# A change to a kernel

A Trainium2 kernel in Tile. Each change is traced through the code before it is run; then its result is given, and at the end why.

## The inputs

From the reference program:

~~~python
D_MODEL = 1024
BATCH = 1
SEQ = 256
DEPTH = 1
PLE_DIM = 256
N_DIFF_HEADS = 8
DIFF_HEAD_DIM = 64
DIFF_V_DIM = 2 * DIFF_HEAD_DIM
N_RET_HEADS = 4
RET_KEY_DIM = 128
RET_VAL_DIM = 2 * RET_KEY_DIM
D_FF = 4 * D_MODEL
Q_BLOCK = 128
RET_CHUNK = 128
EPS = 1e-6
DIFF_QK_W = N_DIFF_HEADS * 2 * DIFF_HEAD_DIM
DIFF_V_W = N_DIFF_HEADS * DIFF_V_DIM
RET_QK_W = N_RET_HEADS * RET_KEY_DIM
RET_V_W = N_RET_HEADS * RET_VAL_DIM
IN_SPLITS = (DIFF_QK_W, DIFF_QK_W, DIFF_V_W,
             RET_QK_W, RET_QK_W, RET_V_W, RET_V_W,
             D_MODEL, D_MODEL)
D_IN = sum(IN_SPLITS)
D_MIX = D_MODEL
MLA_HEADS = 8
MLA_NOPE = 64
MLA_ROPE = 32
MLA_V = 64
MLA_Q_RANK = 384
MLA_KV_RANK = 256
ROPE_BASE = 10000.0
MOBA_HEADS = 8
MOBA_HEAD_DIM = 64
MOBA_BLOCK = 256
MOBA_TOPK = 3
D_FF_2 = 2816
FFN_RES = 0.5
NEG_INF = -1e30
IN_SPLITS_2 = (MLA_Q_RANK, MLA_KV_RANK, MLA_ROPE,
             MOBA_HEADS * MOBA_HEAD_DIM, MOBA_HEADS * MOBA_HEAD_DIM, MOBA_HEADS * MOBA_HEAD_DIM)
def setup_inputs(seed=0):
    out = dict(first_inputs(seed))
    for name, value in second_inputs(seed + 1).items():
        if name != "x":
            out[name + "_2"] = value
    return out
def setup_inputs(seed=0):
    import zlib
    import numpy as np
    out = dict(_drawn_inputs(seed))
    spreads = {}
    factors = {'g_mix': 2.747,
     'lam_k1': 4.012,
     'lam_q2': 4.191,
     'g_diff_sub': 6.138,
     'g_ret_sub': 8.0,
     'g_mlp': 3.106,
     'g_ple': 200.0,
     'ffn1_norm_2': 6.52,
     'mix_norm_2': 6.453,
     'mla_q_norm_2': 8.0,
     'mla_kv_norm_2': 8.0,
     'ffn2_norm_2': 7.572,
     'final_norm_2': 20.45}
    for name, (base, spread) in spreads.items():
        noise = np.random.default_rng([zlib.crc32(name.encode()), seed]).standard_normal(out[name].shape)
        drawn = base * np.exp(spread * noise) if base else spread * noise
        out[name] = __import__('jax').numpy.asarray(drawn.astype(out[name].dtype))
    for name, factor in factors.items():
        out[name] = (out[name] * factor).astype(out[name].dtype)
    return out
~~~

## The kernel

This version passes the check below. Parts that the changes do not touch are left out, as marked.

~~~python
import math
from collections import deque
from contextlib import ExitStack
import numpy as np
import concourse.bacc as bacc
import concourse.bass as bass
import concourse.tile as tile
from concourse import mybir
from concourse.bass_utils import run_bass_kernel_spmd
F32 = mybir.dt.float32
F32R = mybir.dt.float32r
I32 = mybir.dt.int32
AF = mybir.ActivationFunctionType
OP = mybir.AluOpType
AX = mybir.AxisListType
S = 256
D = 1024
EPS = 1e-6
BIG = 1e32
LAM_INIT = 0.8 - 0.6 * math.exp(0.0)
SLOPES = [2.0 ** -(h + 1) for h in range(8)]
MLA_SCALE = 96.0 ** -0.5
RET_SCALE = 128.0 ** -0.5
N_RAW = 3
N_HL = 5
N_R = 12
L_PLE = 2
L_MIX = 3
L_FFN = 3
N_WARM = 6
N_L = 4
N_P = 2
N_F = 10
class Pair:
    def __init__(self, hi, lo):
        self.hi, self.lo = hi, lo
class Banks:
    def __init__(self, ps, name):
        self.tiles = [ps.tile([128, 512], F32, name=f"{name}_{b}") for b in range(2)]
    def __getitem__(self, key):
        return self.tiles[key[1]][(key[0],) + key[2:]]
class Net:
    def __init__(self, nc, tc, ctx, I, out):
        self.nc, self.tc, self.I, self.out = nc, tc, I, out
        self.sb = ctx.enter_context(tc.tile_pool(name="sb", bufs=1))
        self.tmp = ctx.enter_context(tc.tile_pool(name="tmp", bufs=2))
        self.ps = ctx.enter_context(tc.tile_pool(name="ps", bufs=1, space=bass.MemoryType.PSUM))
        ctx.enter_context(tc.manual_schedule())
        self.raw = [self.sb.tile([128, 2048], F32, name=f"raw{i}") for i in range(N_RAW)]
        self.wh = [self.sb.tile([128, 1024], F32R, name=f"wh{i}") for i in range(N_HL)]
        self.wl = [self.sb.tile([128, 1024], F32R, name=f"wl{i}") for i in range(N_HL)]
        self.rfree = deque(self.sb.tile([128, 1024], F32R, name=f"r{i}") for i in range(N_R))
        self.ffree = deque(self.sb.tile([128, 1024], F32, name=f"f{i}") for i in range(N_F))
        self.G = [Banks(self.ps, f"g{i}") for i in range(2)]
        self.B01 = Banks(self.ps, "b01")
        self.B2 = self.ps.tile([128, 512], F32, name="b2")
        self.B3 = self.ps.tile([128, 512], F32, name="b3")
        self.ng = 0
        self.nsmall = 0
        self.pieces = []
        self.units = []
        self.queue = deque()
        self.active = []
        self.wait = 0
        self.held = set()
        self.Lfree = deque(self.sb.tile([128, 2, 384], F32, name=f"L{i}") for i in range(N_L))
        self.pfree = deque(self.sb.tile([128, 2, 384], F32, name=f"pT{i}") for i in range(N_P))
    def R(self):
        self.minr = min(getattr(self, "minr", 99), len(self.rfree) - 1)
        return self.rfree.popleft()
    def Fs(self):
        self.minf = min(getattr(self, "minf", 99), len(self.ffree) - 1)
        return self.ffree.popleft()
    def freeR(self, *ts):
        self.rfree.extend(ts)
    def freeF(self, *ts):
        self.ffree.extend(ts)
    def small(self, n, dt=F32):
        self.nsmall += 1
        return self.sb.tile([128, n], dt, name=f"sm{self.nsmall}")
    def few(self, n, dt=F32):
        return self.tmp.tile([128, 8], dt, name="few", tag="few", bufs=96)[:, :n]
    def pair(self, n):
        hs = [self.R() for _ in range((n + 3) // 4)]
        ls = [self.R() for _ in range((n + 3) // 4)]
        p = Pair([hs[t // 4][:, t % 4 * 256:t % 4 * 256 + 256] for t in range(n)],
                 [ls[t // 4][:, t % 4 * 256:t % 4 * 256 + 256] for t in range(n)])
        p.slots = hs + ls
        p.hs, p.ls = hs, ls
        return p
    def mm(self, out, a, b, start, stop):
        self.nc.tensor.matmul(out, a, b, start=start, stop=stop, skip_group_check=True)
    def mm3(self, out, ah, al, bh, bl, start, stop):
        self.mm(out, ah, bh, start, False)
        self.mm(out, ah, bl, False, False)
        self.mm(out, al, bh, False, stop)
    def tr(self, out, a, n=128):
        self.nc.tensor.transpose(out, a, self.ident[:n, :n])
    def act(self, out, a, f=AF.Copy, **k):
        self.nc.scalar.activation(out, a, f, **k)
    def tt(self, out, a, b, op):
        self.nc.vector.tensor_tensor(out, a, b, op=op)
    def ts(self, out, a, s1, s2, op0, op1=None):
        if op1 is None:
            self.nc.vector.tensor_scalar(out, a, s1, None, op0=op0)
        else:
            self.nc.vector.tensor_scalar(out, a, s1, s2, op0=op0, op1=op1)
    def stt(self, out, a, s, b, op0, op1):
        self.nc.vector.scalar_tensor_tensor(out, a, s, b, op0=op0, op1=op1)
    def sub_hi(self, lo, z, hi):
        self.tt(lo, z, hi.bitcast(F32), OP.subtract)
    def rsqrt(self, ms, n, out=None):
# ... lines 113 to 117 left out
        if n <= 2:
            t = [self.few(1) for _ in range(n)]
            for i in range(3):
                for c in range(n):
                    k = slice(c, c + 1)
                    self.stt(t[c], y[:, k], y[:, k], h[:, k], OP.mult, OP.mult)
                for c in range(n):
                    k = slice(c, c + 1)
                    o = out if i == 2 and out is not None else y
                    self.stt(o[:, k], t[c], 1.5, y[:, k], OP.add, OP.mult)
# ... lines 128 to 135 left out
    def piece(self, parts, units):
        p = len(self.pieces)
        self.pieces.append(parts)
        for i, (off, size, u) in enumerate(units):
            u["piece"], u["off"], u["size"] = p, off, size
            u["last"] = i == len(units) - 1
            self.units.append(u)
    def dma_piece(self, p, part=None):
        if p >= len(self.pieces):
            return
        raw = self.raw[p % N_RAW]
        for src, off, a, pitch, c0, n in self.pieces[p]:
            dst = raw[:, off:off + a * pitch].rearrange("p (a b) -> p a b", b=pitch)[:, :, c0:c0 + n]
            k = slice(0, a) if part is None else slice(part * (a // 2), (part + 1) * (a // 2))
            self.nc.sync.dma_start(dst[:, k, :], src[:, k, :])
    def wsrc(self, j):
        u = self.units[j]
        n = u["size"]
        return (self.raw[u["piece"] % N_RAW][:, u["off"]:u["off"] + n],
                self.wh[j % N_HL][:, :n], self.wl[j % N_HL][:, :n])
    def split_hi(self, upto):
        while self.nhi <= min(upto, len(self.units) - 1):
            src, hi, _ = self.wsrc(self.nhi)
            self.act(hi, src)
            self.nhi += 1
    def split_lo(self, upto):
        while self.nlo <= min(upto, len(self.units) - 1):
            src, hi, lo = self.wsrc(self.nlo)
            self.sub_hi(lo, src, hi)
            u = self.units[self.nlo]
            if u["last"]:
                self.dma_piece(u["piece"] + N_RAW)
            self.nlo += 1
    @staticmethod
    def wap(w, r0, nk, c0, n):
        return w[r0:r0 + 128 * nk, c0:c0 + n].rearrange("(k p) n -> p k n", p=128)
    def unit(self, pe, pre=None, post=None):
        return {"pe": pe, "pre": pre, "post": post}
    def run_units(self):
        held = deque()
        for i, u in enumerate(self.units):
            self.at = i
# ... lines 178 to 186 left out
            if u["post"]:
                held.append(u["post"])
            while held and (self.xstat or not getattr(held[0], "scaled", False)):
                held.popleft()()
    def launch(self, gen, gap=1, when=None):
        self.queue.append((gen, gap, when, self.at + 2))
    def step(self):
        for g in list(self.active):
            try:
                next(g)
            except StopIteration:
                self.active.remove(g)
        self.wait -= 1
        while self.queue and self.wait <= 0:
# ... lines 201 to 207 left out
    def now(self, gen):
        self.active.append(gen)
    def want(self, *banks):
        while self.held & set(banks):
            yield
    def get(self, free):
        while not free:
            yield
        return free.popleft()
    def drain(self, cond):
        n = 0
        while not cond():
            self.at += 1
            self.step()
            n += 1
            assert n < 200, "tasks do not end"
        self.drained = getattr(self, "drained", 0) + n
    def ws_pe(self, outs, act, kts, first, last, n=512):
        def pe(hi, lo):
            js, ts = range(len(kts)), range(n // 128)
            for j, t in ([(j, t) for t in ts for j in js] if last else [(j, t) for j in js for t in ts]):
                c = slice(j * n + t * 128, j * n + t * 128 + 128)
                a, kt = act(), kts[j]
                self.mm3(outs()[t], hi[:, c], lo[:, c], a.hi[kt], a.lo[kt],
                         first and j == 0 and t % 2 == 0, last and j == len(kts) - 1)
        return pe
    def as_pe(self, outs, act, kts, n, first, last, blocks=(0, 1)):
        def pe(hi, lo):
            a = act()
            for j, kt in enumerate(kts):
                for b in blocks:
                    t = slice(b * 128, b * 128 + 128)
                    c = slice(j * n, j * n + n)
                    o = outs()[b]
                    self.mm(o, a.hi[kt][:, t], hi[:, c], first and j == 0, False)
                    self.mm(o, a.hi[kt][:, t], lo[:, c], False, False)
                    self.mm(o, a.lo[kt][:, t], hi[:, c], False, last and j == len(kts) - 1)
        return pe
    def gemm(self, w, act, c0, kind, post, kts=range(8), r0=0, pre=None, n=512, scaled=False, per=None, halves=False):
        kts = list(kts)
        st = {}
        def begin():
            if pre:
                pre()
            st["g"] = self.G[self.ng % 2]
            self.ng += 1
        def outs():
            g = st["g"]
            if kind == "ws":
                return [g[:, t // 2, t % 2 * 256:t % 2 * 256 + 256] for t in range(4)]
            return [g[:, b, :n] for b in range(2)]
        def end():
            post(st["g"])
# ... lines 261 to 263 left out
                def outs2(h=h):
                    return [st["g"][:, h, t * 256:t * 256 + 256] for t in range(2)]
                def end2(h=h):
                    post(st["g"], h)
# ... lines 268 to 290 left out
    def prologue(self):
        nc, sb, I = self.nc, self.sb, self.I
        x = I["x"]
        xt = [self.Fs(), self.Fs()]
        def load_x(h):
            for b in range(2):
                c = slice(h * 512, h * 512 + 512)
                nc.sync.dma_start(xt[b][:, c], x[0, b * 128:b * 128 + 128, c])
# ... lines 299 to 302 left out
        rows0 = sb.tile([8, 128], F32, name="rows0")
        rows = sb.tile([62, 128], F32, name="rows")
        def load_gain(name, n, dst):
            nc.sync.dma_start(dst, bass.AP(tensor=I[name].tensor, offset=I[name].offset, ap=[[128, n], [1, 128]]))
# ... lines 307 to 322 left out
        self.ones = sb.tile([128, 128], F32, name="ones")
        nc.gpsimd.memset(self.ones, 1.0)
        self.ident = sb.tile([128, 128], F32, name="ident")
# ... lines 326 to 328 left out
        self.g = sb.tile([128, 70], F32, name="gains")
        self.rb = sb.tile([128, 256], F32, name="rb")
        self.rb1 = sb.tile([128, 256], F32, name="rb1")
        self.diag = sb.tile([128, 2, 128], F32, name="diag")
        self.acc = [sb.tile([128, 256], F32, name=f"acc{i}") for i in range(2)]
# ... lines 334 to 339 left out
        def warm(n):
            for _ in range(n):
                self.mm(self.G[0][:, 0, 0:128], self.ones, self.ones, True, True)
        def transposes(ts):
            for t in ts:
                for b in range(2):
                    self.tr(banks[t][:, b * 128:b * 128 + 128], xt[b][:, t * 128:t * 128 + 128])
# ... lines 347 to 390 left out
    def gc(self, name):
        r0 = self.gcol[name][0]
        return lambda t: self.g[:, r0 + t:r0 + t + 1]
    def rest_of_prologue(self):
        nc, sb, I = self.nc, self.sb, self.I
        s1, s2 = self.Fs(), self.Fs()
        self.dm = sb.tile([128, 384], F32, name="dm")
# ... lines 398 to 406 left out
        self.pt = sb.tile([128, 2, 256], F32, name="p_tok")
# ... lines 408 to 433 left out
        self.decay = sb.tile([128, 4, 384], F32, name="decay")
# ... lines 435 to 438 left out
    def positions(self):
# ... lines 440 to 443 left out
        P = self.I["positions_2"]
# ... lines 445 to 474 left out
        self.CC = sb.tile([128, 2, 32], F32, name="rope_cos")
        self.SS = sb.tile([128, 2, 32], F32, name="rope_sin")
# ... lines 477 to 484 left out
    def causal(self, t, fill):
        for c in (slice(0, 128), slice(256, 384)):
            self.nc.gpsimd.affine_select(t[:, c], t[:, c], pattern=[[-1, 128]], compare_op=OP.is_ge, fill=fill,
                                         base=0, channel_multiplier=1)
    def make_diag(self, r=None):
        r = self.r if r is None else r
        for b in range(2):
            self.ts(self.diag[:, b, :], self.ident, r[:, b:b + 1], None, OP.mult)
    def bcast(self, rb):
        self.mm(self.B3[:, 256:512], self.ones, self.diag.rearrange("p a b -> p (a b)"), True, True)
        self.act(rb, self.B3[:, 256:512])
    def mean_sq(self, a, o):
        for b in range(2):
            self.mm(o[:, b:b + 1], a[:, b * 128:b * 128 + 128], self.mean_col, True, True)
    def squares(self, ts, weighted=False):
        sq, n = self.Fs(), len(ts)
        c = ts[0] % 4 * 256
# ... lines 502 to 517 left out
    def add_up(self, a, cs):
        for i, c in enumerate(cs[1:]):
            self.nc.gpsimd.tensor_tensor(a, a if i else cs[0], c, op=OP.add)
    def chain(self, ts, weighted=False, late=2):
        yield from self.squares(ts, weighted)
        if ts[-1] < 7:
            return
        for _ in range(late):
# ... lines 526 to 555 left out
    def xtile(self, t):
        return self.xT[t // 4][:, t % 4 * 256:t % 4 * 256 + 256]
# ... lines 558 to 571 left out
    def group_tiles(c, h=None):
        return range(4 * c, 4 * c + 4) if h is None else range(4 * c + 2 * h, 4 * c + 2 * h + 2)
    def drop_x(self):
        if self.xn.slots:
            self.freeR(*self.xn.slots)
            self.xn.slots = []
    def lo_x(self, t, g):
        self.stt(self.nx.lo[t], self.xtile(t), g(t), self.nx.hi[t].bitcast(F32), OP.mult, OP.subtract)
    def rb2(self, rb=None):
        rb = self.rb if rb is None else rb
        return rb[:, None, :].to_broadcast([128, 2, 256])
    @staticmethod
    def v2(ap):
        return ap.rearrange("p (a b) -> p a b", b=256)
    def split2(self, zs, hi, lo):
        for _ in self.split2_later(zs, hi, lo):
            pass
    def split2_later(self, zs, hi, lo):
        cs = [slice(0, 512), slice(512, 1024)]
        for z, c in zip(zs, cs):
            self.act(hi[:, c], z)
        yield
        for z, c in zip(zs, cs):
            self.sub_hi(lo[:, c], z, hi[:, c])
    def ev_rows(self, g, scale=None):
        f = self.Fs()
        for b in range(2):
            z = self.v2(f[:, b * 512:b * 512 + 512])
            if scale is None:
                self.tt(z, self.v2(g[:, b]), self.rb2(), OP.mult)
            else:
                self.stt(z, self.v2(g[:, b]), scale, self.rb2(), OP.mult, OP.mult)
        return f
    def ev_tok(self, g, f=AF.Copy):
        s = self.Fs()
        for b in range(2):
            self.act(s[:, b * 512:b * 512 + 512], g[:, b], f, scale=self.r[:, b:b + 1])
        return s
    def block1_mix(self):
        w = self.I["w_in"][0]
        X = lambda: self.xn
        self.qa, self.ka, self.va = {}, {}, {}
        def qk(dst, key, c0, scale=None):
            def post(g):
                dst[key] = self.ev_rows(g, scale)
            self.gemm(w, X, c0, "ws", post, scaled=True)
        def vv(dst, key, c0, after=None):
            def post(g):
                dst[key] = self.ev_tok(g)
                if after:
                    after()
            self.gemm(w, X, c0, "as", post, scaled=True)
        self.dn = [0, 0]
        self.dss = [self.small(8), self.small(8)]
        self.dY = [None, None]
        self.dfin = [False, False]
        self.ret = {}
        self.rn = 0
        self.rss = self.small(8)
        self.rY = {}
        self.rg = {}
        self.rfin = False
        self.gate = {}
        def heads(i):
            def go():
                self.dY[i] = self.Fs()
                if i == 0:
                    self.ya, self.yr = self.pair(8), self.pair(8)
                for l in range(4):
                    self.launch(self.diff_head(i, l), 3)
                self.launch(self.diff_norm(i), 1, lambda: self.dn[i] == 4)
            return go
# ... lines 644 to 649 left out
        def rets():
            for c in range(2):
                self.rY[c] = self.Fs()
            for h in range(4):
                self.launch(self.ret_head(h), 2)
            self.launch(self.ret_norm(), 1, lambda: self.rn == 4 and len(self.rg) == 2)
        vv(self.ret, "v1", 4608, rets)
        def gr(c):
            def post(g):
                self.rg[c] = self.ev_tok(g, AF.Silu)
            self.gemm(w, X, 5120 + 512 * c, "as", post)
# ... lines 661 to 664 left out
        vv(self.va, 1, 2560, heads(1))
        def gate(key, c0, drop=False):
            def sigmoid(f):
                self.act(f, f, AF.Sigmoid)
                yield
            def post(g):
                self.gate[key] = self.ev_rows(g)
                self.now(sigmoid(self.gate[key]))
                if drop:
                    self.drop_x()
            self.gemm(w, X, c0, "ws", post)
# ... lines 676 to 680 left out
        def post_r(c):
            def post(g):
                f = self.gate["r", c]
                for b in range(2):
                    s = slice(b * 512, b * 512 + 512)
                    self.tt(f[:, s], f[:, s], g[:, b], OP.mult)
            return post
        def post_a(c):
            def post(g):
                f, a = self.gate["r", c], self.gate["a", c]
                hi, lo = self.mix.hs[c], self.mix.ls[c]
                for b in range(2):
                    s = slice(b * 512, b * 512 + 512)
                    self.tt(a[:, s], a[:, s], g[:, b], OP.mult)
                    self.tt(a[:, s], a[:, s], f[:, s], OP.add)
                self.split2([a[:, 0:512], a[:, 512:1024]], hi, lo)
                self.freeF(f, a)
                if c == 1:
                    self.freeR(*self.ya.slots, *self.yr.slots)
            return post
        def need(cond):
            return lambda: self.drain(cond)
        for c in range(2):
            self.gemm(self.I["w_branch_ret"][0], yr, 512 * c, "ws", post_r(c), pre=need(lambda: self.rfin))
        def need_a():
            self.drain(lambda: self.dfin[0] and self.dfin[1])
            if not hasattr(self, "mix"):
                self.mix = self.pair(8)
        for c in range(2):
            self.gemm(self.I["w_branch_diff"][0], ya, 512 * c, "ws", post_a(c), pre=need_a)
        def post_o(c):
            def post(g, h=None):
                def add(t):
                    i = t % 4
                    self.tt(self.xtile(t), self.xtile(t), g[:, i // 2, i % 2 * 256:i % 2 * 256 + 256], OP.add)
                ts = self.group_tiles(c, h)
                self.new_x(ts, add, self.gc("g_mlp"))
                if ts[-1] == 7:
                    self.freeR(*self.mix.slots)
                self.now(self.chain(ts))
            return post
        for c in range(2):
            self.gemm(self.I["w_out"][0], lambda: self.mix, 512 * c, "ws", post_o(c), halves=c == 1)
    def scores(self, q, k):
        for e in range(2):
            self.mm(self.B01[:, e, 0:128], q[e][:, 0:128], k[e][:, 0:128], True, True)
        for e in range(2):
            self.mm(self.B01[:, e, 128:384], q[e][:, 128:256], k[e], True, True)
    def softmax(self, logits, L):
        logits(L)
        nm, s, rs = self.few(4), self.few(4), self.few(4)
        for b, c in ((0, slice(0, 128)), (1, slice(128, 384))):
            self.nc.vector.tensor_reduce(nm[:, 2 * b:2 * b + 2], L[:, :, c], axis=AX.X, op=OP.max, negate=True)
        yield
        for b, c in ((0, slice(0, 128)), (1, slice(128, 384))):
            for e in range(2):
                i = 2 * b + e
                self.act(L[:, e, c], L[:, e, c], AF.Exp, bias=nm[:, i:i + 1], accum_out=s[:, i:i + 1])
        yield
        self.nc.vector.reciprocal(rs, s)
        return rs
    def probsT(self, ps, src, dst):
        for i in range(3):
            self.tr(ps[:, i * 128:i * 128 + 128], src[:, i * 128:i * 128 + 128])
        self.act(dst, ps[:, 0:384])
    def values(self, o, n, pT, v):
        for qb, ks in ((0, (0,)), (1, (0, 1))):
            for kb in ks:
                t = slice(qb * 128, qb * 128 + 128) if kb == 0 else slice(256, 384)
                self.mm(o[:, qb * n:qb * n + n], pT[:, t], v(kb), kb == 0, kb == qb)
    def diff_head(self, i, l):
        h = 4 * i + l
        c = slice(l * 256, l * 256 + 256)
        rows = (slice(0, 64), slice(64, 128))
        L = yield from self.get(self.Lfree)
        yield from self.want("B01")
        self.scores([self.qa[i][r, c] for r in rows], [self.ka[i][r, c] for r in rows])
        def logits(L):
            for e in range(2):
                self.stt(L[:, e], self.dm, -SLOPES[h], self.B01[:, e, 0:384], OP.mult, OP.add)
        rs = yield from self.softmax(logits, L)
        rl = self.few(2)
        self.ts(rl, rs[:, 1::2], self.lam[:, 0:1], None, OP.mult)
        for b, cc in ((0, slice(0, 128)), (1, slice(128, 384))):
            self.ts(L[:, 1, cc], L[:, 1, cc], rl[:, b:b + 1], None, OP.mult)
            self.stt(L[:, 0, cc], L[:, 0, cc], rs[:, 2 * b:2 * b + 1], L[:, 1, cc], OP.mult, OP.subtract)
        yield
        yield
        pT = yield from self.get(self.pfree)
        yield from self.want("B2")
        self.probsT(self.B2, L[:, 0], pT[:, 0])
        self.Lfree.append(L)
        yield
        yield from self.want("B3")
        o = self.B3[:, 0:256]
        self.values(o, 128, pT[:, 0], lambda kb: self.va[i][:, kb * 512 + l * 128:kb * 512 + l * 128 + 128])
        self.pfree.append(pT)
        Y = self.dY[i][:, c]
        self.act(Y, o)
        junk = self.tmp.tile([128, 256], F32, name="jk", tag="jk", bufs=1)
        for b in range(2):
            bs = slice(b * 128, b * 128 + 128)
            self.act(junk[:, bs], Y[:, bs], AF.Square, accum_out=self.dss[i][:, 2 * l + b:2 * l + b + 1])
        self.dn[i] += 1
    def split_rows(self, o, g, hi, lo):
        for a, gc, h in zip(o, g, hi):
            self.act(h, a, scale=gc)
        yield
        for a, gc, h, l in zip(o, g, hi, lo):
            self.stt(l, a, gc, h.bitcast(F32), OP.mult, OP.subtract)
    def diff_norm(self, i):
        self.freeF(self.qa[i], self.ka[i], self.va[i])
        ms = self.few(8)
        self.ts(ms, self.dss[i], 1.0 / 128, EPS, OP.mult, OP.add)
        r = self.rsqrt(ms, 8, self.dss[i])
        yield
        Y = self.dY[i]
        for l in range(4):
            for b in range(2):
                s = Y[:, l * 256 + b * 128:l * 256 + b * 128 + 128]
                self.ts(s, s, r[:, 2 * l + b:2 * l + b + 1], None, OP.mult)
        yield
        yield
        for p in range(2):
            yield from self.want("B2")
            self.held.add("B2")
            for l in (2 * p, 2 * p + 1):
                for b in range(2):
                    self.tr(self.B2[:, l % 2 * 256 + b * 128:l % 2 * 256 + b * 128 + 128],
                            Y[:, l * 256 + b * 128:l * 256 + b * 128 + 128])
            t = 4 * i + 2 * p
            yield from self.split_rows([self.B2[:, 0:256], self.B2[:, 256:512]], [self.gd[:, 0:1]] * 2,
                                       self.ya.hi[t:t + 2], self.ya.lo[t:t + 2])
            self.held.remove("B2")
            yield
        self.freeF(Y)
        self.dfin[i] = True
    def ret_head(self, h):
        c = slice(h * 256, h * 256 + 256)
        q, k = self.ret["q"][:, c], self.ret["k"][:, c]
        p = self.B2
        pT = yield from self.get(self.pfree)
        yield from self.want("B2")
        self.mm(p[:, 0:256], k[:, 0:128], q, True, True)
        self.mm(p[:, 256:384], k[:, 128:256], q[:, 128:256], True, True)
        self.stt(pT[:, 0], p[:, 0:384], RET_SCALE, self.decay[:, h, :], OP.mult, OP.mult)
        yield
        yield
        yield from self.want("B3")
        o = self.B3
        v = self.ret[f"v{h // 2}"]
        self.values(o, 256, pT[:, 0], lambda kb: v[:, kb * 512 + h % 2 * 256:kb * 512 + h % 2 * 256 + 256])
        self.pfree.append(pT)
        Y = self.rY[h // 2][:, h % 2 * 512:h % 2 * 512 + 512]
        self.act(Y, o)
        junk = self.tmp.tile([128, 256], F32, name="jk", tag="jk", bufs=1)
        for b in range(2):
            self.act(junk, Y[:, b * 256:b * 256 + 256], AF.Square, accum_out=self.rss[:, 2 * h + b:2 * h + b + 1])
        self.rn += 1
    def ret_norm(self):
        self.freeF(*self.ret.values())
        ms = self.few(8)
        self.ts(ms, self.rss, 1.0 / 256, EPS, OP.mult, OP.add)
        r = self.rsqrt(ms, 8, self.rss)
        yield
        def scale(h):
            for b in range(2):
                s = self.rY[h // 2][:, h % 2 * 512 + b * 256:h % 2 * 512 + b * 256 + 256]
                g = self.rg[h // 2][:, b * 512 + h % 2 * 256:b * 512 + h % 2 * 256 + 256]
                self.stt(s, s, r[:, 2 * h + b:2 * h + b + 1], g, OP.mult, OP.mult)
        scale(0)
        yield
        gr = self.gc("g_ret_sub")
        for h in range(4):
            if h < 3:
                scale(h + 1)
            yield from self.want("B3")
            self.held.add("B3")
            Y = self.rY[h // 2][:, h % 2 * 512:h % 2 * 512 + 512]
            o = [self.B3[:, j * 256:j * 256 + 256] for j in range(2)]
            for j in range(2):
                for b in range(2):
                    self.tr(o[j][:, b * 128:b * 128 + 128], Y[:, b * 256 + j * 128:b * 256 + j * 128 + 128])
            yield from self.split_rows(o, [gr(2 * h), gr(2 * h + 1)], self.yr.hi[2 * h:2 * h + 2],
                                       self.yr.lo[2 * h:2 * h + 2])
            self.held.remove("B3")
            yield
        self.freeF(*self.rY.values(), *self.rg.values())
        self.rfin = True
    def down_tiles(self):
        return [self.B01[:, t // 2, t % 2 * 256:t % 2 * 256 + 256] for t in range(4)] + \
               [(self.B2, self.B3)[t // 2][:, t % 2 * 256:t % 2 * 256 + 256] for t in range(4)]
    def down(self, w, i, r0, act, nk, first, last, post):
        for c in range(2):
# ... lines 875 to 887 left out
    def split_free(self, f, hh):
        yield from self.split2_later([f[:, 0:512], f[:, 512:1024]], hh.hs[0], hh.ls[0])
        self.freeF(f)
    def relu_ffn(self):
        w1, w2 = self.I["w_ff1"][0], self.I["w_ff2"][0]
        self.h = {}
        def up(i):
            def post(g):
                hh = self.h[i] = self.pair(4)
                f = self.ev_rows(g)
                zs = [f[:, 0:512], f[:, 512:1024]]
                for z in zs:
                    self.stt(z, z, 0.0, z, OP.max, OP.mult)
                self.now(self.split_free(f, hh))
            self.gemm(w1, lambda: self.xn, 512 * i, "ws", post, scaled=True)
        def dn(i):
            def post(c, h=None):
                if c == 1 and h != 0:
                    self.freeR(*self.h[i].slots)
                if i == 7:
                    tiles = self.down_tiles()
                    ts = self.group_tiles(c, h)
                    self.new_x(ts, lambda t: self.tt(self.xtile(t), self.xtile(t), tiles[t], OP.add), self.gc("g_ple"))
                    self.now(self.chain(ts))
            self.down(w2, i, 512 * i, lambda: self.h[i], 4, i == 0, i == 7, post)
# ... lines 913 to 920 left out
    def also(f, g):
        def both():
            if f:
                f()
            g()
        return both
    def side_of_ffn(self):
        self.now(self.p_split())
        self.now(self.positions())
    def p_split(self):
        slot = self.R()
        self.pp = Pair([slot[:, 0:256], slot[:, 256:512]], [slot[:, 512:768], slot[:, 768:1024]])
        self.pp_slot = slot
        g = self.G[self.ng % 2]
        self.ng += 1
        for j in range(2):
            for b in range(2):
                self.tr(g[:, 0, j * 256 + b * 128:j * 256 + b * 128 + 128], self.pt[:, b, j * 128:j * 128 + 128])
        self.act(slot[:, 0:512], g[:, 0])
        yield
        self.sub_hi(slot[:, 512:1024], g[:, 0], slot[:, 0:512])
    def ple(self):
        self.pw = {}
        def post_p(c):
            def post(g):
                f = self.pw[c] = self.Fs()
                for b in range(2):
                    self.act(f[:, b * 512:b * 512 + 512], g[:, b])
                if c == 1:
                    self.freeR(self.pp_slot)
            return post
        for c in range(2):
            self.gemm(self.I["w_ple"][0], lambda: self.pp, 512 * c, "ws", post_p(c), kts=range(2))
        def post_g(c):
            def post(g, h=None):
# ... lines 956 to 963 left out
                def add(t):
                    if t % 2 == 0:
                        b = t % 4 // 2
                        self.tt(sg[b], sg[b], f[:, b * 512:b * 512 + 512], OP.mult)
                        x = self.xT[c][:, b * 512:b * 512 + 512]
                        self.tt(x, x, sg[b], OP.add)
                ts = self.group_tiles(c, h)
                self.new_x(ts, add, lambda t: self.gg[:, t:t + 1])
                if h != 0:
                    self.freeF(f, t)
                self.x1_done = False
                self.now(self.chain(ts, True, L_PLE))
            return post
        for c in range(2):
            self.gemm(self.I["w_ple_gate"][0], lambda: self.xn, 512 * c, "ws", post_g(c), scaled=True, halves=c == 1)
    def swiglu(self, pre, g_next, final=False):
        wg, wu, wd = (self.I[f"{pre}_w_{n}_2"][0] for n in ("gate", "up", "down"))
        self.h = {}
        sg = {}
        def silu(f, n=1024):
            self.act(f[:, 0:n], f[:, 0:n], AF.Silu)
            yield
            for c in range(0, n, 512):
                self.tt(self.v2(f[:, c:c + 512]), self.v2(f[:, c:c + 512]), self.rb2(), OP.mult)
        def gate(i):
            def post(g):
                f = sg[i] = self.ev_rows(g)
                self.now(silu(f))
            self.gemm(wg, lambda: self.xn, 512 * i, "ws", post, scaled=True)
        def up(i):
            def post(g):
                hh = self.h[i] = self.pair(4)
                f = sg[i]
                for b in range(2):
                    s = slice(b * 512, b * 512 + 512)
                    self.tt(f[:, s], f[:, s], g[:, b], OP.mult)
                self.now(self.split_free(f, hh))
            self.gemm(wu, lambda: self.xn, 512 * i, "ws", post)
        def both():
            st = {}
            def begin():
                st["g"] = self.G[self.ng % 2]
                self.ng += 1
            def outs():
                return [st["g"][:, t // 2, t % 2 * 256:t % 2 * 256 + 256] for t in range(4)]
            def post():
                self.now(later(st["g"]))
            def later(g):
                hh = self.h[5] = self.pair(2)
                f = self.Fs()
                self.tt(self.v2(f[:, 0:512]), self.v2(g[:, 0]), self.rb2(), OP.mult)
                yield
                yield from silu(f, 512)
                self.tt(f[:, 0:512], f[:, 0:512], g[:, 1], OP.mult)
                yield
                self.act(hh.hs[0][:, 0:512], f[:, 0:512])
                yield
                self.sub_hi(hh.ls[0][:, 0:512], f[:, 0:512], hh.hs[0][:, 0:512])
                self.freeF(f)
            for i in range(2):
# ... lines 1024 to 1034 left out
            def post(c):
                if c == 1:
                    self.freeR(*self.h[i].slots)
                if i == 5:
                    assert self.x1_done
                    tiles = self.down_tiles()
                    for ts in [range(4)] if c == 0 else [range(4, 6), range(6, 8)]:
                        self.new_x(ts, lambda t: self.stt(self.xtile(t), tiles[t], 0.5, self.xtile(t), OP.mult, OP.add),
                                   self.gc(g_next))
                        self.now(self.chain(ts, late=L_MIX))
# ... lines 1045 to 1055 left out
        def outs(c):
            return lambda: [self.B01[:, c, :], (self.B2, self.B3)[c]]
# ... lines 1058 to 1070 left out
        def fin():
            self.fss = self.small(4)
            for c in range(2):
                self.finish(0, c)
            for c in range(2):
                for f, hi, lo in self.put_off[c]:
                    f(hi, lo)
                self.finish(1, c)
# ... lines 1079 to 1081 left out
    def first_block(self, outs, i, kts, c):
        def pe(hi, lo):
            self.as_pe(outs, lambda: self.h[i], kts, 512, False, i == 5, (0,))(hi, lo)
            self.put_off[c].append((self.as_pe(outs, lambda: self.h[i], kts, 512, False, i == 5, (1,)), hi, lo))
        return pe
# ... lines 1087 to 1105 left out
        def put_out():
            self.stt(f[:, s], f[:, s], r, self.grow[:, s], OP.mult, OP.mult)
            self.nc.sync.dma_start(self.out[0, rows, s], f[:, s])
# ... lines 1109 to 1111 left out
    def x_tokens(self):
# ... lines 1113 to 1121 left out
        for c in range(2):
            for b in range(2):
# ... lines 1124 to 1126 left out
                for i in range(4):
                    self.tr(p[:, i * 128:i * 128 + 128], self.xtile(4 * c + i)[:, b * 128:b * 128 + 128])
                self.act(self.xtok[b][:, c * 512:c * 512 + 512], p)
                yield
        self.freeF(*self.xT)
    def block2_mix(self):
        w = self.I["w_in_2"][0]
        X = lambda: self.xn
        self.cF = {}
        self.latent = False
        self.m = {}
        self.mla = {"n": 0}
        self.nmo = 0
        def post_c(c):
            def post(g):
                for b in range(2):
                    if c == 0:
                        self.cF[b] = self.Fs()
                    self.act(self.cF[b][:, c * 336:c * 336 + 336], g[:, b, 0:336])
                if c == 1:
                    self.now(self.latents())
            return post
# ... lines 1149 to 1151 left out
        def uq(i):
            def post(g):
                f = self.mla["qF", i] = self.Fs()
                for b in range(2):
                    self.act(f[:, b * 384:b * 384 + 384], g[:, b, 0:384], scale=self.rq[:, b:b + 1])
                self.now(self.rope(f))
            self.gemm(wq, lambda: self.cq, 384 * i, "as", post, kts=range(3), n=384,
                      pre=lambda: self.drain(lambda: self.latent))
        def ukv(i):
            def post(g):
# ... lines 1162 to 1164 left out
                for b in range(2):
                    kv = g[:, b].rearrange("p (h c) -> p h c", c=128)
                    fk = f[:, b * 384:b * 384 + 384].rearrange("p (h c) -> p h c", c=96)
                    self.act(fk[:, :, 0:64], kv[:, :, 0:64], scale=self.rkv[:, b:b + 1])
                    s = slice(b * 512 + i * 256, b * 512 + i * 256 + 256)
                    v = self.mla["v"][:, s].rearrange("p (h c) -> p h c", c=64)
                    self.act(v, kv[:, :, 64:128], scale=self.rkv[:, b:b + 1])
                    self.nc.vector.tensor_copy(fk[:, :, 64:96], self.kr[:, b, None, :].to_broadcast([128, 4, 32]))
                if i == 1:
                    self.freeR(*self.cT)
# ... lines 1175 to 1177 left out
        def moba():
            for j in range(4):
                self.launch(self.attn_pair(j, "moba"))
        def post_m(key, scale):
            def post(g):
                self.m[key] = self.ev_rows(g, scale)
                if key == "k":
                    moba()
            return post
        def post_mv(g):
            self.drop_x()
            self.m["v"] = self.ev_tok(g)
        self.gemm(w, X, 672, "ws", post_m("q", 0.125), scaled=True)
        for i in range(2):
            uq(i)
# ... lines 1193 to 1199 left out
        def out_unit(k):
            def begin():
                if k == 0:
                    for c in range(2):
                        st[c] = self.G[self.ng % 2]
                        self.ng += 1
                self.drain(lambda: (("mla", "moba")[k // 4], k % 4) in self.adone)
            def pe(hi, lo):
                o = self.oT[k // 4]
                for t in range(8):
                    c, p = slice(t * 128, t * 128 + 128), st[t // 4][:, t % 4 // 2, t % 2 * 256:t % 2 * 256 + 256]
                    self.mm3(p, hi[:, c], lo[:, c], o.hi[k % 4], o.lo[k % 4], k == 0 and t % 2 == 0, k == 7)
            def post():
                for c in range(2):
                    self.post_o2(c, st[c])
# ... lines 1215 to 1218 left out
    def post_o2(self, c, g):
        def add(t):
            i = t % 4
            self.tt(self.xtile(t), self.xtile(t), g[:, i // 2, i % 2 * 256:i % 2 * 256 + 256], OP.add)
        for ts in [range(4)] if c == 0 else [range(4, 6), range(6, 8)]:
            self.new_x(ts, add, self.gc("ffn2_norm_2"))
            self.now(self.chain(ts, late=L_FFN))
        if c == 1:
            self.freeR(*self.oT[0].slots, *self.oT[1].slots)
            self.now(self.x_tokens())
    def latents(self):
        ss, ms = self.few(4), self.few(4)
        junk = self.Fs()
        for b in range(2):
            self.act(junk[:, 0:384], self.cF[b][:, 0:384], AF.Square, scale=self.r[:, b:b + 1], accum_out=ss[:, b:b + 1])
            self.act(junk[:, 384:640], self.cF[b][:, 384:640], AF.Square, scale=self.r[:, b:b + 1],
                     accum_out=ss[:, 2 + b:3 + b])
        yield
# ... lines 1237 to 1241 left out
        def tiles(ts, o, bank):
            yield from self.want(bank)
            self.held.add(bank)
            for t, p in zip(ts, o):
                for b in range(2):
                    self.tr(p[:, b * 128:b * 128 + 128], self.cF[b][:, t * 128:t * 128 + 128])
            yield from self.split_rows(o, [gs[t] for t in ts], [his[t] for t in ts], [los[t] for t in ts])
            self.held.remove(bank)
        yield from tiles((0, 1), [self.B2[:, 0:256], self.B2[:, 256:512]], "B2")
        self.ts(ms[:, 0:2], ss[:, 0:2], 1.0 / 384, EPS, OP.mult, OP.add)
        self.ts(ms[:, 2:4], ss[:, 2:4], 1.0 / 256, EPS, OP.mult, OP.add)
# ... lines 1253 to 1256 left out
        self.cq, self.ckv = Pair(his[:3], los[:3]), Pair(his[3:], los[3:])
        yield from tiles((2, 3), [self.B3[:, 0:256], self.B3[:, 256:512]], "B3")
        yield from tiles((4,), [self.B01[:, 0, 0:256]], "B01")
        self.latent = True
        yield
        kr = self.kr = self.sb.tile([128, 2, 32], F32, name="kr")
        t1, t2 = (junk[:, i:i + 64].rearrange("p (b c) -> p b c", c=32) for i in (0, 64))
        for b in range(2):
            self.ts(t1[:, b], self.cF[b][:, 640:672], self.r[:, b:b + 1], None, OP.mult)
# ... lines 1266 to 1268 left out
        self.tt(kr, t1, t2, OP.add)
        self.freeF(junk, *self.cF.values())
    def rope(self, f):
        t = self.tmp.tile([128, 4, 32], F32, name="rt", tag="rt")
        for b in range(2):
            v = f[:, b * 384:b * 384 + 384].rearrange("p (h c) -> p h c", c=96)
            x, x1, x2 = v[:, :, 64:96], v[:, :, 64:80], v[:, :, 80:96]
            C = self.CC[:, b, None, :].to_broadcast([128, 4, 32])
            s1 = self.SS[:, b, None, 0:16].to_broadcast([128, 4, 16])
            s2 = self.SS[:, b, None, 16:32].to_broadcast([128, 4, 16])
            self.tt(t[:, :, 0:16], x2, s1, OP.mult)
            self.tt(t[:, :, 16:32], x1, s2, OP.mult)
# ... lines 1281 to 1283 left out
    def attn_pair(self, j, kind):
        if kind == "mla":
            qf, kf = self.mla["qF", j // 2], self.mla["kF", j // 2]
            T = self.Fs()
            yield from self.want("B2", "B3")
            for e in range(2):
                p = (self.B2, self.B3)[e]
                for i, f in enumerate((qf, kf)):
                    for b in range(2):
                        c = b * 384 + (j % 2 * 2 + e) * 96
                        self.tr(p[0:96, i * 256 + b * 128:i * 256 + b * 128 + 128], f[:, c:c + 96])
                self.act(T[0:96, e * 512:e * 512 + 512], p[0:96, :])
            yield
            if j % 2:
                self.freeF(qf, kf)
            q, k = ([T[0:96, e * 512 + i:e * 512 + i + 256] for e in range(2)] for i in (0, 256))
            v, key = self.mla["v"], 0
            def logits(L):
                for e in range(2):
                    self.stt(L[:, e], self.B01[:, e, 0:384], MLA_SCALE, self.mask, OP.mult, OP.add)
        else:
            c = slice(j * 256, j * 256 + 256)
            rows = (slice(0, 64), slice(64, 128))
            q, k = ([self.m[n][r, c] for r in rows] for n in "qk")
            v, key = None, 1
            def logits(L):
                for e in range(2):
                    self.stt(L[:, e], self.dm2, -SLOPES[2 * j + e], self.B01[:, e, 0:384], OP.mult, OP.add)
        L = yield from self.get(self.Lfree)
        yield from self.want("B01")
        self.scores(q, k)
        if kind == "mla":
            self.freeF(T)
        rs = yield from self.softmax(logits, L)
        for b, cc in ((0, slice(0, 128)), (1, slice(128, 384))):
            for e in range(2):
                self.ts(L[:, e, cc], L[:, e, cc], rs[:, 2 * b + e:2 * b + e + 1], None, OP.mult)
        yield
        pT = yield from self.get(self.pfree)
        while v is None:
            v = self.m.get("v")
            if v is None:
                yield
        yield from self.want("B2", "B3")
        for e in range(2):
            self.probsT((self.B2, self.B3)[e], L[:, e], pT[:, e])
        self.Lfree.append(L)
        yield
        if key not in self.oT:
            self.oT[key] = self.pair(4)
        o = self.oT[key]
        yield from self.want("B2")
        self.held.add("B2")
        vc = [v[:, kb * 512 + j * 128:kb * 512 + j * 128 + 128] for kb in range(2)]
        for e in range(2):
            out = self.B2[:, e * 256:e * 256 + 256]
            self.mm(out, vc[0], pT[:, e, 0:256], True, False)
            self.mm(out[:, 128:256], vc[1], pT[:, e, 256:384], False, True)
        self.pfree.append(pT)
        rw = [slice(0, 64), slice(64, 128)]
        src = [self.B2[rw[e], e * 256:e * 256 + 256] for e in range(2)]
        for e in range(2):
            self.act(o.hi[j][rw[e], :], src[e])
        yield
        for e in range(2):
            self.sub_hi(o.lo[j][rw[e], :], src[e], o.hi[j][rw[e], :])
        self.held.remove("B2")
        self.adone.add((kind, j))
        if kind == "mla":
            self.mla["n"] += 1
            if self.mla["n"] == 4:
                self.freeF(self.mla["v"])
        else:
            self.nmo += 1
            if self.nmo == 4:
                self.freeF(*self.m.values())
    def build(self):
        self.oT = {}
        self.block1_mix()
        self.relu_ffn()
        self.ple()
        self.swiglu("ffn1", "mix_norm_2")
        self.block2_mix()
        self.swiglu("ffn2", None, final=True)
        self.prologue()
        self.run_units()
NAMES = [
    "x", "p", "g_mix", "w_in", "lam_q1", "lam_k1", "lam_q2", "lam_k2", "g_diff_sub", "g_ret_sub", "w_branch_diff",
    "w_branch_ret", "w_out", "g_mlp", "w_ff1", "w_ff2", "g_ple", "w_ple_gate", "w_ple", "g_final", "positions_2",
    "ffn1_norm_2", "ffn1_w_gate_2", "ffn1_w_up_2", "ffn1_w_down_2", "mix_norm_2", "w_in_2", "mla_q_norm_2",
    "mla_w_uq_2", "mla_kv_norm_2", "mla_w_ukv_2", "w_out_2", "ffn2_norm_2", "ffn2_w_gate_2", "ffn2_w_up_2",
    "ffn2_w_down_2", "final_norm_2"]
def build(nc, tc, I, out):
    with ExitStack() as ctx:
        Net(nc, tc, ctx, I, out).build()
def kernel(**inputs):
    nc = bacc.Bacc("TRN2", target_bir_lowering=False, num_devices=1)
    arrays, aps = {}, {}
    for name in NAMES:
        a = np.ascontiguousarray(inputs[name])
        arrays[f"in_{name}"] = a
        aps[name] = nc.dram_tensor(f"in_{name}", a.shape, mybir.dt.from_np(a.dtype), kind="ExternalInput").ap()
    out = nc.dram_tensor("out", (1, S, D), F32, kind="ExternalOutput").ap()
    with tile.TileContext(nc) as tc:
        build(nc, tc, aps, out)
    r = run_bass_kernel_spmd(nc, [arrays], core_ids=[0])
    return r.results[0]["out"]
~~~

## The check

Each version is built for the chip and then run in the instruction-level simulator with its race detector on. The run must end, and the outputs must be finite and agree with the reference within bounds. A version can fail by a data race, a semaphore race, a deadlock, NaN or inf, wrong values, a read of memory that it has not written, or a refusal by the build. The simulator fills memory that was never written with NaN and refuses most reads of bytes that still belong to an earlier tile. Tile gives a tile its slot at its first write; tiles of one tag take their slots in the order in which the code first writes them, while other ready work may be reordered; a deadlock over slots is found when the kernel is built. The race detector takes semaphore waits and drains, with what follows from them, as order. Queue order serves between TensorE's matmuls and transposes, except in the row-tile case below; on another engine it does not order a compute instruction's write after an earlier compute instruction's read, whatever the distance. It also counts as data races, when nothing orders them, two engines on one PSUM bank and 32-partition quadrant, reads included; two matmuls from different row tiles of one tiling mode into one bank and quadrant; and two Pool instructions in which different Q7 cores both read or both write the same 16 partitions, the cores being counted from each operand's start partition. A wait on an engine's compute instruction covers its earlier compute instructions. Most reads of SBUF or PSUM bytes last written under another tensor's name are refused, padding included.

## Change 1, to the kernel above

~~~diff
--- before.py
+++ after.py
@@ -27,6 +27,9 @@
 L_PLE = 2
 L_MIX = 3
 L_FFN = 3
+Y1 = 0
+Y2 = 1
+Y3 = 1
 N_WARM = 6
 N_L = 4
 N_P = 2
@@ -777,7 +780,7 @@
         self.pfree.append(pT)
         Y = self.dY[i][:, c]
         self.act(Y, o)
-        junk = self.tmp.tile([128, 256], F32, name="jk", tag="jk", bufs=1)
+        junk = self.tmp.tile([128, 256], F32, name="jk", tag="jk", bufs=2)
         for b in range(2):
             bs = slice(b * 128, b * 128 + 128)
             self.act(junk[:, bs], Y[:, bs], AF.Square, accum_out=self.dss[i][:, 2 * l + b:2 * l + b + 1])
@@ -833,7 +836,7 @@
         self.pfree.append(pT)
         Y = self.rY[h // 2][:, h % 2 * 512:h % 2 * 512 + 512]
         self.act(Y, o)
-        junk = self.tmp.tile([128, 256], F32, name="jk", tag="jk", bufs=1)
+        junk = self.tmp.tile([128, 256], F32, name="jk", tag="jk", bufs=2)
         for b in range(2):
             self.act(junk, Y[:, b * 256:b * 256 + 256], AF.Square, accum_out=self.rss[:, 2 * h + b:2 * h + b + 1])
         self.rn += 1
@@ -1315,10 +1318,8 @@
         if kind == "mla":
             self.freeF(T)
         rs = yield from self.softmax(logits, L)
-        for b, cc in ((0, slice(0, 128)), (1, slice(128, 384))):
-            for e in range(2):
-                self.ts(L[:, e, cc], L[:, e, cc], rs[:, 2 * b + e:2 * b + e + 1], None, OP.mult)
-        yield
+        for _ in range(Y1):
+            yield
         pT = yield from self.get(self.pfree)
         while v is None:
             v = self.m.get("v")
@@ -1328,26 +1329,34 @@
         for e in range(2):
             self.probsT((self.B2, self.B3)[e], L[:, e], pT[:, e])
         self.Lfree.append(L)
-        yield
+        for _ in range(Y2):
+            yield
         if key not in self.oT:
             self.oT[key] = self.pair(4)
         o = self.oT[key]
         yield from self.want("B2")
-        self.held.add("B2")
-        vc = [v[:, kb * 512 + j * 128:kb * 512 + j * 128 + 128] for kb in range(2)]
-        for e in range(2):
-            out = self.B2[:, e * 256:e * 256 + 256]
-            self.mm(out, vc[0], pT[:, e, 0:256], True, False)
-            self.mm(out[:, 128:256], vc[1], pT[:, e, 256:384], False, True)
+        p = self.B2[:, 0:256].rearrange("p (b e d) -> p b e d", e=2, d=64)
+        for b, ks in ((0, (0,)), (1, (0, 1))):
+            for e in range(2):
+                for kb in ks:
+                    t = slice(b * 128, b * 128 + 128) if kb == 0 else slice(256, 384)
+                    self.mm(p[:, b, e], pT[:, e, t], v[:, kb * 512 + j * 128 + e * 64:kb * 512 + j * 128 + e * 64 + 64],
+                            b == e == kb == 0, kb == b)
         self.pfree.append(pT)
-        rw = [slice(0, 64), slice(64, 128)]
-        src = [self.B2[rw[e], e * 256:e * 256 + 256] for e in range(2)]
-        for e in range(2):
-            self.act(o.hi[j][rw[e], :], src[e])
-        yield
-        for e in range(2):
-            self.sub_hi(o.lo[j][rw[e], :], src[e], o.hi[j][rw[e], :])
-        self.held.remove("B2")
+        y = self.tmp.tile([128, 256], F32, name="jk", tag="jk", bufs=2)
+        self.tt(y.rearrange("p (n d) -> p n d", d=64), self.B2[:, 0:256].rearrange("p (n d) -> p n d", d=64),
+                rs[:, :, None].to_broadcast([128, 4, 64]), OP.mult)
+        for _ in range(Y3):
+            yield
+        yield from self.want("B3")
+        self.held.add("B3")
+        z = self.B3[:, 0:256]
+        for b in range(2):
+            self.tr(z[:, b * 128:b * 128 + 128], y[:, b * 128:b * 128 + 128])
+        self.act(o.hi[j], z)
+        yield
+        self.sub_hi(o.lo[j], z, o.hi[j])
+        self.held.remove("B3")
         self.adone.add((kind, j))
         if kind == "mla":
             self.mla["n"] += 1
~~~

### Trace

1. The hunks, in order.
 - Constants Y1=0, Y2=1, Y3=1 are added.
 - `junk` in `diff_head` and in `ret_head` goes from bufs=1 to bufs=2 on tag "jk" (1 KiB per partition per slot).
 - `attn_pair` loses the four `ts` scalings of L by `rs`, and the yield after them.
 - The yield after `probsT` becomes a loop of Y2.
 - The value product swaps operands and writes B2[:, 0:256] as (b e d). B2 is no longer held.
 - A new "jk" tile `y` takes B2 times `rs` on VectorE.
 - After Y3 yields, B3 is wanted and held, two transposes go into B3[:, 0:256], and `o.hi[j]` and `o.lo[j]` are written from there.

2. Shapes of the product. `pT[:, e, t]` is keys × 128 queries and is now stationary. `v[:, kb*512+j*128+e*64 : +64]` is keys × 64. The output is 128 queries × 64 in `p[:, b, e]`, columns (2b+e)*64. For b=0, `t` is 0:128. For b=1 it is 128:256 with kb=0 and 256:384 with kb=1. `probsT` puts query block 1 against key block 0 in 128:256 and the diagonal in 256:384, so this agrees.

3. Is the start flag right? `b == e == kb == 0` holds only when all three are zero. That first matmul clears the written-bits of bank B2 over all four quadrants, as the Trainium skill's PSUM page describes. (0,1,0), (1,0,0) and (1,1,0) then meet clear bits and overwrite. (1,0,1) and (1,1,1) find set bits and add. All six are traced without a yield, so no foreign start falls between them. The sums are right.

4. Scale. `s[:, 2b+e]` is the row sum of block b, head e, and `rs` is its reciprocal. `y` block n = 2b+e meets `rs[:, n]`, broadcast over 64. Queries are on partitions in both. The row maximum is subtracted before Exp, so each sum is at least about 1 and no inf arises. Dividing after the product is the same algebra. `rs` is a "few" slot out of 96 and is written by `reciprocal` before this read.

5. Operand legality. The new `tt` has one PSUM input and one SBUF input, fp32, on VectorE. The transposes take fp32 `y` and `ident`, full 128×128. `y` block b holds (e d) in columns, so z has partition e*64+d and column b*128+query. The old code put head e in rows `rw[e]` with queries along the columns, the same layout. `act` writes F32R `o.hi[j]`, and `sub_hi` reads z and `o.hi[j]` bitcast. All of these are legal.

6. Can B2 be overwritten now that it is not held? The product and the `tt` that reads it are traced with no yield between them. Any later writer of B2 comes after that read and Tile orders it. B3 is held from the transposes to `sub_hi`, and `tiles`, `ret_norm`, `probsT` callers and the mla transposes all use `want`. `bcast` touches only B3[:, 256:512]. That suspicion closes.

7. Slots of "jk". The old junk was never read, so one slot sufficed. `y` lives from its `tt` across at least one yield and any wait on B3, until its transposes. How many can be live at once in traced order? Stages after launch for moba: s1 scores, s2 exp, s3 probsT (needs a pT, v, and B2 and B3 unheld), s4 product and `y`, s5 takes B3 and transposes, s6 `sub_hi` and release.

8. Evenly spaced pairs, one per step, P0 first: P0 s3 at t3, s4 t4, s5 t5, s6 t6. P1 s4 t5, s5 t6, s6 t7. P2 reaches s3 at t5 but B3 is held by P0, then by P1 at t6, so it runs s3 at t7. P3 has the other pT and also runs s3 at t7. At t8 both write `y` and append their pT. Two are live: this fits.

9. What of P4 and P5? If they stand at s3, then in t8, later in `active`, they take the two pT slots just freed, and B3 is unheld, so both run `probsT`. At t9: P2 takes B3 and transposes y2. P3 finds B3 held and keeps y3. P4 writes y4 into y2's slot. P5 writes y5 while y3 and y4 are both live. That is three tiles for two slots.

10. Would that third tile merely wait? y5's `tt` on VectorE needs y3's slot, released after P3's transposes. Those write B3, which P2's `sub_hi` still has to read. P2's `sub_hi` is on VectorE, traced at t10 behind y5's `tt`. The cycle is: `tt`(y5) waits for the transpose of y3, which waits for `sub_hi`(P2), which stands behind `tt`(y5). Under `manual_schedule()` nothing moves ahead, so this is a true deadlock.

11. Does such bunching occur? Step 9 needs two pairs leaving s3 together with two more ready behind them. The mobas could do this alone if "v" came late enough: `moba()` is launched by the "k" post, and `while v is None: ... yield` would let mobas 0 and 1 hold both pT slots until "v" arrives, while 2 and 3 wait in `get(self.pfree)`. On arrival 0 and 1 run s3 together. In the next step they write `y` and free both pTs, and 2 and 3 run `probsT`. One step later moba 0 has B3, moba 1 keeps its `y`, moba 2 takes the free slot and moba 3 is the third. The mla pairs just ahead bunch by step 8 and can do the same to the first mobas. N_L = 4 allows four pairs with an L.

12. The launch order of ukv, k and v (block2_mix) and the body of `step` are left out, so the exact spacing is not settled. If the mobas are spaced one per step with v ready and nothing behind, step 8 shows two slots suffice. The default gap of 1 and eight pairs in succession make the crowded case plausible.

13. Space: one extra KiB of "jk" is small. Write-after-read on `o`, `y` and the pT slots is tracked by Tile.

14. Weighing: arithmetic, layout, written-bits and bank holds all hold up. The one fault found is "jk" with two slots for `y` tiles kept across yields. It closes into a cycle through B3 and the VectorE queue once two pairs bunch ahead of two others. The forecast is a slot deadlock at build, with real doubt because the launch lines are hidden.

Verdict before the run: it deadlocks (chance of passing: 46 in 100).

### Result

The version deadlocked.

~~~text
DeadlockException: Deadlock detected!
Tile jk_7966 (needed by I-7967, InstTensorTensor from kernel.py::105) is waiting for a slot of tag 'jk' (without tag= or offset=, a tile's tag is its name) of pool 'tmp' (bufs=2); all of that tag's slots are held by jk_7904, jk_7958.
If the tiles on a line above must be live at the same time, raise bufs= for their tag or give some of them another tag.
  line 1396, in kernel: with tile.TileContext(nc) as tc:
~~~

## Trying a fix

Steps 9 and 10 found it: I-7967 is the third pair's `tt` (105 is that helper's line), `jk_7966` its `y`, and `jk_7904` and `jk_7958` likely earlier `y` tiles. A repair must secure B3 before the product, leaving no yield before `y`'s transposes.

~~~diff
--- before.py
+++ after.py
@@ -30,5 +30,5 @@
 Y1 = 0
 Y2 = 1
-Y3 = 1
+Y3 = 0
 N_WARM = 6
 N_L = 4
@@ -1335,5 +1335,5 @@
             self.oT[key] = self.pair(4)
         o = self.oT[key]
-        yield from self.want("B2")
+        yield from self.want("B2", "B3")
         p = self.B2[:, 0:256].rearrange("p (b e d) -> p b e d", e=2, d=64)
         for b, ks in ((0, (0,)), (1, (0, 1))):
~~~

With B3 unheld before the product and Y3 at 0, the later `want("B3")` passes at once, so each `y` is written and transposed before another pair is stepped. Two slots then suffice, with no added space. A waiting pair keeps its pT for longer, which shifts later pool use, but holding B3 for one yield resembles the old hold on B2. A hidden race or pool shortage remains the smaller risk. Chance of passing: 84 in 100.

The patched version passed the check.

The run confirms that two slots now suffice; the patched version was not run on a chip. The patch cures the fault: no yield stands between `y` and its transposes. It gives up the `Y3` yield and any product traced while B3 is held. "A repair must secure B3" is too strong: enough `jk` slots, space permitting, should also do, though that was not run. The message does not say which pair's `tt` I-7967 is, so "third pair's" can mean only the third `y` live at once; in step 9 that is P5's and in step 11 moba 3's.

## Why change 1 failed

A slot is given again only when the last use of its tile is done, so where the order on an engine is fixed, as under `manual_schedule()`, a ring of two serves only if the release of a third tile's slot never waits for work that stands behind that tile's own write on its engine. The message gives the wanted tile and the holders of both slots. What the holders wait for, the cycle through B3 and the VectorE queue, is step 10's account, which the message does not print. Before the change `junk` was never read and lived across no yield, and `attn_pair` took no `jk` tile at all.

On a chip. The build stops while the instructions are being ordered, so no program exists and nothing reaches a chip.

The trace in hindsight. Steps 7, 9 and 10 decided it, and they hold. Step 10's "nothing moves ahead" rests on `manual_schedule()`, whose behaviour is not printed. `tiles`, `ret_norm`, the `probsT` callers and the mla transposes, which step 6 names, are printed and do use `want`; users of B3 in left-out lines, such as those of `down`, could not be checked. Step 9 is conditional, and step 11's mla bunching is likewise a guess at the spacing.

The failing result settles step 12's doubt that a crowded case occurs. It does not say which pairs, mla or moba, met. The patched version passed with two slots, which agrees with the count, but its two edits were not tested apart.

To carry over. When a scratch tile of a small ring becomes live across yields, as in a wait for a held bank, count how many coroutines can hold one at once in traced order, including those that a freed slot of another ring lets in together, and check whether anything that the slot's release waits for, such as the last read of a held bank, stands behind the write that lacks a slot.
